# A change to a kernel

A Trainium2 kernel in raw Bass. Each change is traced through the code before it is run; then its result is given, and at the end why.

## The inputs

From the reference program:

~~~python
D_MODEL = 1024
BATCH = 1
SEQ = 512
DEPTH = 1
MOBA_HEADS = 8
MOBA_HEAD_DIM = 64
MOBA_BLOCK = 256
MOBA_TOPK = 3
MOBA_Q_CHUNK = 32
GLA_HEADS = 4
GLA_DK = D_MODEL // 2 // GLA_HEADS
GLA_DV = D_MODEL // GLA_HEADS
GLA_GATE_RANK = 16
GLA_GATE_TAU = 16.0
GLA_CHUNK = 64
T5_BUCKETS = 32
T5_MAX_DIST = 128
D_FF = 4 * D_MODEL
EPS = 1e-6
MOBA_WIDTH = MOBA_HEADS * MOBA_HEAD_DIM
GLA_K_WIDTH = GLA_HEADS * GLA_DK
GLA_V_WIDTH = GLA_HEADS * GLA_DV
IN_SPLIT_SIZES = (MOBA_WIDTH, MOBA_WIDTH, MOBA_WIDTH,
                  GLA_K_WIDTH, GLA_K_WIDTH, GLA_V_WIDTH, GLA_GATE_RANK, GLA_V_WIDTH,
                  D_MODEL, D_MODEL)
IN_SPLIT_POINTS = tuple(sum(IN_SPLIT_SIZES[:i + 1]) for i in range(len(IN_SPLIT_SIZES) - 1))
D_IN = sum(IN_SPLIT_SIZES)
DEPTH_2 = 2
FOX_HEADS = 8
FOX_HEAD_DIM = 64
FOX_WIDTH = FOX_HEADS * FOX_HEAD_DIM
RET_HEADS = 4
RET_HEAD_DIM = 128
RET_WIDTH = RET_HEADS * RET_HEAD_DIM
MIX_WIDTH = FOX_WIDTH + RET_WIDTH
D_FF_2 = 4 * D_MODEL
def setup_inputs(seed=0):
    out = dict(first_inputs(seed))
    for name, value in second_inputs(seed + 1).items():
        if name != "x":
            out[name + "_2"] = value
    return out
def setup_inputs(seed=0):
    import zlib
    import numpy as np
    out = dict(_drawn_inputs(seed))
    spreads = {}
    factors = {'moba_q_norm_g': 8.0,
     'moba_k_norm_g': 8.0,
     'gla_gate_bias': 3.581,
     'gla_out_norm_g': 3.25,
     'ret_gn_g_2': 8.0}
    for name, (base, spread) in spreads.items():
        noise = np.random.default_rng([zlib.crc32(name.encode()), seed]).standard_normal(out[name].shape)
        drawn = base * np.exp(spread * noise) if base else spread * noise
        out[name] = jnp.asarray(drawn.astype(out[name].dtype))
    for name, factor in factors.items():
        out[name] = (out[name] * factor).astype(out[name].dtype)
    return out
~~~

## The kernel

This version passes the check below. Parts that the changes do not touch are left out, as marked.

~~~python
from contextlib import ExitStack
import numpy as np
import concourse.bass as bass
from concourse import mybir
F32 = mybir.dt.float32
F32R = mybir.dt.float32r
BF16 = mybir.dt.bfloat16
U32 = mybir.dt.uint32
ALU = mybir.AluOpType
ACT = mybir.ActivationFunctionType
KB = 1024
S = 512
NEG = -1.0e30
C_ID, C_BLK, C_GM, C_CM, C_COS, C_SIN, C_DEC, C_OH, C_END = 0, 128, 256, 384, 512, 1024, 1536, 3584, 4224
V_G1, V_G2, V_MQ, V_MK, V_GB, V_GO, V_LN1G, V_LN1B, V_LN2G, V_LN2B, V_RG, V_BF, V_T5, V_END = (
    0, 8, 16, 17, 18, 22, 24, 40, 56, 72, 88, 96, 98, 106)
# ... lines 17 to 48 left out
    def __init__(self, handle):
        self.h, self.n = handle, 0
class Queue:
    def __init__(self, sem):
        self.sem, self.ops, self.seen = sem, [], {}
    def op(self, fn, *waits, sem=None, inc=1, signal=True):
        need = {}
        for s, v in flat(waits):
            if v > self.seen.get(s, 0):
                need[s] = max(need.get(s, 0), v)
        self.seen.update(need)
        s = (sem or self.sem) if signal else None
        if s:
            s.n += inc
        self.ops.append((list(need.items()), fn, s, inc))
        return (s, s.n) if s else None
    def run(self, eng):
        for need, fn, s, inc in self.ops:
# ... lines 67 to 69 left out
            if s:
                ins.then_inc(s.h, inc)
def build(nc, xT, w_in, gate_up, w_bm, w_bg, w_out, w_up, w_down, w_in2, w_out2, w_ff1, w_ff2,
          consts, params, out, vrev, cneg):
    ctx = ExitStack()
    with ctx:
        base = -(-nc.sbuf_base // 64) * 64
        def at(name, off_kb, shape, dt=F32):
            return nc.alloc_sbuf_tensor_at(name, shape, dt, offset=base + int(off_kb * KB))
        def sem(name):
            return Sem(ctx.enter_context(nc.semaphore(name)))
        PE, V, A, G, SP = (Queue(sem(n)) for n in ("s_pe", "s_dve", "s_act", "s_pool", "s_sp"))
        s_st = [sem(f"s_stage{i}") for i in range(2)]
        s_whi, s_wlo, s_wpe = sem("s_whi"), sem("s_wlo"), sem("s_wpe")
# ... lines 84 to 88 left out
        g0 = 112
        cst = at("cst", g0, [128, 256])
        ones = at("ones", g0 + 1, [128, 128])
        onec = at("onec", g0 + 1.5, [128, 128])
        onev = at("onev", g0 + 2, [128, 128])
        prm = at("prm", g0 + 2.5, [128, V_END])
# ... lines 95 to 99 left out
        rB = at("rB", g0 + 5, [128, S])
        tB = at("tB", g0 + 7, [128, S])
        accq = at("accq", g0 + 9, [128, S])
        g0 -= 1
        H = at("H", g0 + 12, [128, 8, S])
        ident, blk = cst[:, 0:128], cst[:, 128:256]
        epsc = rcol[:, 8:9]
        eps5 = rcol[:, 9:10]
        rtok = rcol[:, 0:4]
        banks = [ctx.enter_context(nc.psum_tensor(f"ps{i}", [128, 512], F32)) for i in range(8)]
        free = [None] * 8
        def done(*queues):
            return [(q.sem, q.sem.n) for q in queues]
        slabs, pieces = [], []
        def slab(src, k0, k1, c0, c1, kind):
# ... lines 115 to 120 left out
            slabs.append((v, nk, ncol))
            for j, c in enumerate(cuts):
                pieces.append((n, c, j == len(cuts) - 1))
        def cols(src, c0, c1, k0=0, k1=8):
            for c in range(c0, c1, 256):
                slab(src, k0, k1, c, min(c + 256, c1), "T")
# ... lines 127 to 130 left out
        cols(w_in, 0, 1024)
        values(w_in, 1024, 1536)
        cols(w_in, 3584, 3600)
        cols(w_in, 1536, 2560)
        values(w_in, 2560, 3584)
        cols(w_in, 3600, 4624)
        cols(w_in, 4624, 5648)
        cols(w_in, 5648, 6672)
        for c in (0, 512):
            slab(w_bm, 0, 4, c, c + 512, "B")
        cols(w_bg, 0, 1024)
        cols(w_out, 0, 1024)
        for g in range(4):
# ... lines 144 to 152 stand in the diff
            cols(w_out2[L], 0, 1024)
            for g in range(4):
                cols(w_ff1[L], 1024 * g, 1024 * g + 1024)
                cols(w_ff2[L], 0, 1024, 8 * g, 8 * g + 8)
        st_landed, st_free = {}, [None, None]
        w_tok, w_free = {}, [None] * 4
        state = {"slab": 0, "prep": 0, "use": 0, "bank": 0}
        def load_slab():
            n = state["slab"]
            if n == len(slabs):
                return
            state["slab"] += 1
            v, nk, ncol = slabs[n]
            dst = stage[n % 2][:, 0:nk * ncol].rearrange("p (k c) -> p k c", k=nk)
            st_landed[n] = SP.op(lambda e: e.dma_start(dst, v), st_free[n % 2], sem=s_st[n % 2], inc=16)
        def prepare():
            i = state["prep"]
            if i == len(pieces):
                return
            state["prep"] += 1
            n, (k0, k1, c0, c1), last = pieces[i]
            _, nk, ncol = slabs[n]
            src = stage[n % 2][:, 0:nk * ncol].rearrange("p (k c) -> p k c", k=nk)[:, k0:k1, c0:c1]
            size = (k1 - k0) * (c1 - c0)
            hi, lo = (w[i % 4][:, 0:size].rearrange("p (k c) -> p k c", k=k1 - k0) for w in (wh, wl))
            t_hi = A.op(lambda e: e.activation(hi, src, ACT.Copy), st_landed[n], w_free[i % 4], sem=s_whi)
            t_lo = V.op(lambda e: e.tensor_tensor(lo, src, hi.bitcast(F32), ALU.subtract),
                        st_landed[n], t_hi, w_free[i % 4], sem=s_wlo)
            w_tok[i] = (hi, lo, t_hi, t_lo)
# ... lines 182 to 203 stand in the diff
            state["bank"] += 1
            return b
        def gemm(x, nk, evac):
            i, w = piece()
            width = w[0].shape[2]
            for c0 in range(0, width, 128):
                m = min(128, width - c0)
                b = next_bank()
                o = banks[b][0:m, :]
                for k in range(nk):
                    t = product(o, w, k, slice(c0, c0 + m), x, k, k == 0, k == nk - 1, free[b] if k == 0 else None)
                    tick()
                free[b] = evac(o, t)
            w_free[i % 4] = x.free = t
        def gemm_pair(x, evac0, evac1, order=range(8), between=None):
            two = [(piece(), next_bank()) for _ in range(2)]
            for n, k in enumerate(order):
                for (i, w), b in two:
                    t = product(banks[b][:, :], w, k, slice(0, 128), x, k, n == 0, n == 7, free[b] if n == 0 else None)
                    if n == 7:
                        w_free[i % 4] = t
                        x.free = t
                        free[b] = t
                    tick()
            if between:
                between()
            for ((i, w), b), evac in zip(two, (evac0, evac1)):
                free[b] = evac(banks[b][:, :], free[b])
        def gemm_tok(x, evac):
            for q in range(4):
                i, (hi, lo, t_hi, t_lo) = piece()
                for b in range(4):
                    for k in range(2):
                        kk = 2 * q + k
                        sl = slice(128 * b, 128 * b + 128)
# ... lines 239 to 244 left out
                        t = PE.op(lambda e, k=k, kk=kk, sl=sl, o=o, lo=lo: e.matmul(o, x.hi[:, kk, sl], lo[:, k, :],
                                                                                    start=False, stop=(kk == 7)),
                                  t_lo, sem=s_wpe, signal=(k == 1))
# ... lines 248 to 253 left out
        background, pace = [], [0.0, 0.0]
# ... lines 255 to 271 left out
        def spaced(what, n):
            for f in what:
                for _ in range(n):
                    yield
                f()
# ... lines 277 to 279 left out
        def split(x, k, src, t_src, sc=None, after=None):
            hi, lo = x.hi[:, k, :], x.lo[:, k, :]
            if sc is None:
                t1 = A.op(lambda e: e.activation(hi, src, ACT.Copy), t_src, x.free, after)
                t2 = V.op(lambda e: e.tensor_tensor(lo, src, hi.bitcast(F32), ALU.subtract), t1, t_src, x.free, after)
            else:
                t1 = A.op(lambda e: e.activation(hi, src, ACT.Copy, scale=sc), t_src, x.free, after)
                t2 = V.op(lambda e: e.scalar_tensor_tensor(out=lo, in0=src, scalar=sc, in1=hi.bitcast(F32),
                                                           op0=ALU.mult, op1=ALU.subtract), t1, t_src, x.free, after)
            x.t[k] = [t1, t2]
            return [t1, t2]
        s_c = [sem(f"s_load{i}") for i in range(14)]
        xv = xT.rearrange("(k p) t -> p k t", p=128)
        def load_x(k):
            return SP.op(lambda e: e.dma_start(H[:, 2 * k:2 * k + 2, :], xv[:, 2 * k:2 * k + 2, :]),
                         sem=s_c[k], inc=16)
        t_prm = A.op(lambda e: e.dma_start(prm[:, :], params), sem=s_c[4], inc=16)
        t_x = [load_x(0)]
# ... lines 298 to 300 left out
        t_cst = A.op(lambda e: e.dma_start(cst[:, :], consts[:, 0:256]), sem=s_c[5], inc=16)
        cm2 = at("cm2", g0 + 72, [128, 256])
        t_cm2 = A.op(lambda e: e.dma_start(cm2[:, :], consts[:, 256:512]), sem=s_c[11], inc=16)
        oh = at("oh", g0 + 60, [33, 640])
        t_oh = A.op(lambda e: e.dma_start(oh[:, :], consts[0:33, C_OH:C_OH + 640]), sem=s_c[6], inc=16)
        gup = at("gup", g0 + 92, [16, 512])
        t_gup = A.op(lambda e: e.dma_start(gup[:, :], gate_up), sem=s_c[7], inc=16)
# ... lines 308 to 321 left out
        sq = [at("sq0", g0 + 76, [128, S]), at("sq1", g0 + 78, [128, S])]
        def stats(t_in, src, get, tiles, bank, scaled, eps, dst, extra=None):
            t_acc = None
            for n, k in enumerate(tiles):
                s = sq[n % 2]
                t_s = A.op(lambda e, k=k, s=s: e.activation(s[:, :], get(k), ACT.Square), t_in[k], sq_free[n % 2])
                t_m = PE.op(lambda e, s=s, n=n: e.matmul(banks[bank][:, :], scaled, s[:, :], start=(n == 0),
                                                    stop=(n == len(tiles) - 1)), t_s, free[bank] if n == 0 else None,
                            t_const)
                sq_free[n % 2] = t_m
            t = A.op(lambda e: e.activation(tB[:, :], banks[bank][:, :], ACT.Ln, bias=eps), t_m, rb_free[0])
            free[bank] = t
            t = A.op(lambda e: e.activation(dst, tB[:, :], ACT.Exp, scale=-0.5), t, extra)
            rb_free[0] = t
            return t
        sq_free, rb_free = [None, None], [None]
        t_acc = None
# ... lines 339 to 348 left out
        def rms_scale(t_acc, rb_use=None):
            t_m = PE.op(lambda e: e.matmul(banks[4][:, :], onec[:, :], accq[:, :], start=True, stop=True),
                        t_acc, free[4], t_const)
            t = A.op(lambda e: e.activation(tB[:, :], banks[4][:, :], ACT.Ln, bias=epsc), t_m, rb_free[0], t_const)
            free[4] = t
            t = A.op(lambda e: e.activation(rB[:, :], tB[:, :], ACT.Exp, scale=-0.5), t, rb_use)
            rb_free[0] = t
            t_rB[:] = [t]
        t_rB, t_rtok = [], []
# ... lines 358 to 374 left out
        def t5_bias():
# ... lines 376 to 384 left out
            t = SP.op(lambda e: e.dma_start(vrev, many), t, sem=s_c[8], inc=16)
            src = bass.AP(tensor=vrev.tensor, offset=vrev.offset + 127, ap=[[639, 128], [128 * 640, 8], [1, S]])
            return SP.op(lambda e: e.dma_start(E[:, :, :], src), t, t_xread, sem=s_c[9], inc=16)
# ... lines 388 to 485 left out
            def ev(o, t):
                t_qk[j] = to_sb(qk[:, j, :], t_rB)(o, t)
                return t_qk[j]
            return ev
        gemm_pair(P, ev_qk(0), ev_qk(1), between=first_scale)
# ... lines 491 to 518 left out
        pace[0] = 0.56
# ... lines 520 to 522 left out
            def ev(o, t, j=j):
                t_gqk[j] = to_sb(gqk[:, j, :], t_rB)(o, t)
                return t_gqk[j]
# ... lines 526 to 537 left out
        on = at("on", g0 + 60, [128, 8, S])
# ... lines 539 to 557 left out
        def gla():
            last = [tg0, tg1]
            for hd in range(4):
# ... lines 561 to 601 left out
                for n in range(7):
# ... lines 603 to 609 left out
                    else:
                        t_s = V.op(lambda e, n=n, b=b: e.scalar_tensor_tensor(
# ... lines 612 to 647 left out
                for vh in range(2):
                    o = on[:, 2 * hd + vh, :]
                    t2 = V.op(lambda e, o=o, vh=vh: e.scalar_tensor_tensor(
# ... lines 651 to 653 left out
                last = [last, t2, t_s, t_at]
                yield
        background.append(gla())
        pace[0] = 0.62
        t_go, t_gm = [None] * 8, [None] * 8
        for j in range(8):
            def ev(o, t, j=j):
                t_go[j] = V.op(lambda e: e.tensor_tensor(go[:, j, :], o, rB[:, :], ALU.mult), t, t_rB, t_moba)
                return t_go[j]
            gemm(P, 8, ev)
        for j in range(8):
            def ev(o, t, j=j):
                t_gm[j] = V.op(lambda e: e.tensor_tensor(gm[:, j, :], o, rB[:, :], ALU.mult), t, t_rB, t_moba)
                return t_gm[j]
# ... lines 668 to 684 left out
        background.append(spaced([lambda j=j: gate_output(j) for j in range(8)], 3))
        background.append(spaced([lambda j=j: sigmoid_of(gm, j, t_gm) for j in range(8)], 3))
        pace[0] = 1.0
        for j in range(8):
            def ev(o, t, j=j):
                t_gg[j] = V.op(lambda e: e.tensor_tensor(gh[:, j, :], o, rB[:, :], ALU.mult), t, t_gla)
                return t_gg[j]
# ... lines 692 to 694 left out
        background.append(spaced([lambda j=j: sigmoid_of(gg, j, t_gg) for j in range(8)], 1))
        background.append(spaced([lambda j=j: split(P, j, go[:, j, :], t_go[j]) for j in range(8)], 2))
        xr = at("xr", g0 + 60, [128, 8, S])
        t_x = SP.op(lambda e: e.dma_start(xr[:, :, :], xv),
                    done(PE, V, A), sem=s_c[10], inc=16)
        jj = [0]
        def ev_bm(o, t):
            j = jj[0]
            jj[0] += 1
            t_gm[j] = V.op(lambda e: e.tensor_tensor(gm[:, j, :], o, gm[:, j, :], ALU.mult), t, t_gm[j])
            return t_gm[j]
        for _ in range(4):
            gemm(Q, 4, ev_bm)
        finish_background()
        for j in range(8):
            def ev(o, t, j=j):
                t1 = V.op(lambda e: e.tensor_tensor(gg[:, j, :], o, gg[:, j, :], ALU.mult), t, t_gg[j])
                t2 = V.op(lambda e: e.tensor_tensor(gg[:, j, :], gg[:, j, :], gm[:, j, :], ALU.add), t1, t_gm[j])
                t_gg[j] = t2
                return t1
            gemm(P, 8, ev)
            split(Q, j, gg[:, j, :], t_gg[j])
        t_h = [None] * 8
        t_acc = None
        for j in range(8):
            def ev(o, t, j=j):
                t_h[j] = V.op(lambda e: e.tensor_tensor(H[:, j, :], o, xr[:, j, :], ALU.add), t, t_x, Q.t[j])
                return t_h[j]
            gemm(Q, 8, ev)
            split(P, j, H[:, j, :], t_h[j], prm[:, V_G2 + j:V_G2 + j + 1])
            s = sq[j % 2]
            t_s = A.op(lambda e, j=j, s=s: e.activation(s[:, :], H[:, j, :], ACT.Square), t_h[j], sq_free[j % 2])
            if j == 0:
                t_acc = V.op(lambda e: e.tensor_copy(accq[:, :], sq[0][:, :]), t_s, done(PE))
# ... lines 729 to 755 stand in the diff
                                out=H[:, j, :], in0=H[:, j, :], scalar=first, in1=o, op0=ALU.mult, op1=ALU.add),
                                t, t_h[j])
                        else:
                            t_h[j] = V.op(lambda e: e.tensor_tensor(H[:, j, :], H[:, j, :], o, ALU.add), t, t_h[j])
                        return t_h[j]
# ... lines 761 to 792 stand in the diff
        PT = [at(f"x_PT", g0 + 60, [128, 4, S])]
        Cb = [at(f"x_Cb{i}", g0 + 68 + 2 * i, [128, S]) for i in range(2)]
        bi = [at(f"x_bi{i}", g0 + 72 + 2 * i, [128, S]) for i in range(2)]
        rqk = at(f"x_rqk", g0 + 80, [128, 6, S])
        rqk2 = at(f"x_rqk2", 96 + 8 + 4, [128, 2, S])
        rv = at(f"x_rv", 80 + 8, [128, 4, S])
        tab = at(f"x_tab", 96 + 8, [128, 2, S])
        cs = at(f"x_cs", g0 + 92, [8, S])
        ra = at(f"x_ra", g0 + 76, [128, S])
        rb = at(f"x_rb", g0 + 78, [128, S])
        dec = at(f"x_dec", g0 + 28, [128, 4, S])
        IT = at(f"x_IT", g0 + 36, [128, 4, S])
        rg = at(f"x_rg", g0 + 44, [128, 4, S])
        yr = at(f"x_yr", g0 + 52, [128, 4, S])
        sg = at(f"x_sg", g0 + 60, [128, 4, S])
        wk = at(f"x_wk", g0 + 68, [128, S])
        for L in range(2):
            t_ph = done(V, A, PE)
            s_l = [sem(f"s_L{L}_{i}") for i in range(5)]
            s_cb = [sem(f"s_cb{L}_{i}") for i in range(2)]
# ... lines 813 to 829 stand in the diff
            def ev_fl(o, t, L=L):
                t3, t2 = log_sigmoid(o, prm[0:8, V_BF + L:V_BF + L + 1], 8, t, t_ph, t_ph, lsg, lsb)
                box.append(t3)
                return t2
            gemm(P, 8, ev_fl)
            one8 = pS[2][0:8, :]
            t1 = V.op(lambda e: e.memset(one8, 1.0), t_ph)
# ... lines 837 to 842 stand in the diff
            t_cq = V.op(lambda e: e.tensor_copy(stat[:, 96:128], banks[6][:, 0:32]), t1)
            free[6] = t_cq
            pS_free[:], PT_free[:] = [t_cn, t_cn, t_c, t_c], [t_ph, t_ph]
            bias_read[:] = [t_ph, t_ph]
            t_Cb = {}
            cb_read = [None] * 8
            def load_cb(h, L=L):
                src = cneg[L][h:h + 1, :]
                t_Cb[h] = SP.op(lambda e: e.dma_start(Cb[h % 2][:, :], bass.AP(
                    tensor=src.tensor, offset=src.offset, ap=[[0, 128], [1, S]])),
                    t_cn, cb_read[h - 2] if h >= 2 else None, sem=s_cb[h % 2], inc=16)
            load_cb(0)
            load_cb(1)
            def fox_bias(h, i):
# ... lines 857 to 860 left out
                t = G.op(lambda e: e.tensor_scalar(bi[n % 2][:, 0:w], Cb[h % 2][:, 0:w],
                                                   stat[:, 96 + 8 * i + h:97 + 8 * i + h], None, ALU.add),
# ... lines 863 to 866 left out
            def fox_done(j, o, t):
                t1 = A.op(lambda e: e.activation(Q.hi[:, j, :], o, ACT.Copy), t, Q.free)
                t2 = V.op(lambda e: e.tensor_tensor(Q.lo[:, j, :], o, Q.hi[:, j, :].bitcast(F32), ALU.subtract), t1)
# ... lines 870 to 877 left out
            t_r = [None] * 8
            r_free = [t_ph]
            def rdst(j):
                return rqk[:, j, :] if j < 6 else rqk2[:, j - 6, :]
            for j in range(8):
                def ev(o, t, j=j):
                    sc = 1.0 if j < 4 else float(128 ** -0.5)
                    t1 = V.op(lambda e: e.scalar_tensor_tensor(out=ra[:, :], in0=o, scalar=sc, in1=tab[:, 0, :],
                                                               op0=ALU.mult, op1=ALU.mult), t, t_tab, r_free[0])
                    t2 = V.op(lambda e: e.scalar_tensor_tensor(out=rb[0:64, :], in0=o[64:128, :], scalar=sc,
                                                               in1=tab[64:128, 1, :], op0=ALU.mult, op1=ALU.mult),
                              r_free[0])
                    t3 = V.op(lambda e: e.scalar_tensor_tensor(out=rb[64:128, :], in0=o[0:64, :], scalar=sc,
                                                               in1=tab[0:64, 1, :], op0=ALU.mult, op1=ALU.mult))
                    t_r[j] = V.op(lambda e: e.tensor_tensor(rdst(j), ra[:, :], rb[:, :], ALU.add), t1, t3, t_c, Q.free)
                    r_free[0] = t_r[j]
                    return t3
                gemm(P, 8, ev)
            t_rv = [None] * 4
            def ev_rv(b, o, t):
                t_rv[b] = V.op(lambda e: e.tensor_copy(rv[:, b, :], o), t, Q.free)
                return t_rv[b]
            gemm_tok(P, ev_rv)
            finish_background()
            t_fox = [Q.t[3], PT_free, pS_free, free[4:8], bias_read]
# ... lines 903 to 910 stand in the diff
                        w = S - 128 * j
                        b = 4 + j % 2
                        t = PE.op(lambda e, h=h, j=j, b=b, w=w: e.matmul(
                            banks[b][:, 0:w], rdst(4 + h)[:, 128 * j:128 * j + 128], rdst(h)[:, 128 * j:S],
                            start=True, stop=True), t_r[h], t_r[4 + h], free[b])
                        t = V.op(lambda e, h=h, j=j, b=b, w=w: e.tensor_tensor(
                            IT[:, j, 0:w], banks[b][:, 0:w], dec[:, h, 0:w], ALU.mult), t, t_dec, it_free)
# ... lines 918 to 924 stand in the diff
                            banks[6][:, 128 * j:S], rv[:, j, 128 * h:128 * h + 128], IT[:, j, 0:w],
                            start=(j == 0), stop=(j == 3)), t_it, t_rv, free[6])
# ... lines 927 to 956 stand in the diff
                    t_rg[j] = A.op(lambda e: e.activation(rg[:, j, :], o, ACT.Copy), t, t_fox)
                    return t_rg[j]
                gemm(P, 8, ev)
            finish_background()
            t_ret = done(PE, V)
            ts = A.op(lambda e: e.activation(sg[:, :, :], rg[:, :, :], ACT.Sigmoid), t_rg, t_fox)
            for j in range(4):
# ... lines 964 to 992 stand in the diff
        @block.scalar
        def _(e):
            A.run(e)
        @block.vector
        def _(e):
            V.run(e)
        @block.tensor
        def _(e):
            PE.run(e)
def kernel(**inputs):
# ... lines 1003 to 1009 left out
    prm = _np.zeros((128, V_END), _np.float32)
    prm[:, V_G1:V_G1 + 8] = column(a["norm1_g"][0])
    prm[:, V_G2:V_G2 + 8] = column(a["norm2_g"][0])
    for at, name in ((V_MQ, "moba_q_norm_g"), (V_MK, "moba_k_norm_g")):
        prm[0:64, at] = a[name][0]
        prm[64:128, at] = a[name][0]
    prm[:, V_GB:V_GB + 4] = column(a["gla_gate_bias"][0])
    prm[:, V_GO:V_GO + 2] = column(a["gla_out_norm_g"][0])
    for at, name in ((V_LN1G, "ln1_g_2"), (V_LN1B, "ln1_b_2"), (V_LN2G, "ln2_g_2"), (V_LN2B, "ln2_b_2")):
# ... lines 1019 to 1041 left out
~~~

## The check

Each version is built for the chip and then run in the instruction-level simulator with its race detector on. The run must end, and the outputs must be finite and agree with the reference within bounds. A version can fail by a data race, a semaphore race, a deadlock, NaN or inf, wrong values, a read of memory that it has not written, or a refusal by the build. The simulator fills memory that was never written with NaN and refuses most reads of bytes that still belong to an earlier tile.

## Change 1, to the kernel above

~~~diff
--- before.py
+++ after.py
@@ -144,9 +144,10 @@
             cols(w_up, 1024 * g, 1024 * g + 1024)
             cols(w_down, 0, 1024, 8 * g, 8 * g + 8)
         for L in range(2):
-            cols(w_in2[L], 0, 1024)
+            cols(w_in2[L], 0, 256)
+            cols(w_in2[L], 1536, 1544)
+            cols(w_in2[L], 256, 1024)
             values(w_in2[L], 1024, 1536)
-            cols(w_in2[L], 1536, 1544)
             cols(w_in2[L], 1544, 2568)
             values(w_in2[L], 2568, 3080)
             cols(w_in2[L], 3080, 3592)
@@ -182,22 +183,22 @@
             if last:
                 st_free[n % 2] = [t_hi, t_lo]
                 load_slab()
-        def piece():
+        def piece(ahead=3):
             i = state["use"]
             state["use"] += 1
-            while state["prep"] < min(i + 3, len(pieces)):
+            while state["prep"] < min(i + ahead, len(pieces)):
                 prepare()
             return i, w_tok[i]
         class Act:
             def __init__(self, hi, lo):
                 self.hi, self.lo, self.t, self.free = hi, lo, [None] * 8, None
         P, Q = Act(Phi, Plo), Act(Qhi, Qlo)
-        def product(o, w, k, c, x, kx, first, last, *waits):
+        def product(o, w, k, c, x, kx, first, last, *waits, tok=slice(0, S), t_x=None):
             hi, lo, t_hi, t_lo = w
-            PE.op(lambda e: e.matmul(o, hi[:, k, c], x.hi[:, kx, :], start=first, stop=False),
-                  t_hi, x.t[kx], list(waits), signal=False)
-            PE.op(lambda e: e.matmul(o, hi[:, k, c], x.lo[:, kx, :], start=False, stop=False), signal=False)
-            return PE.op(lambda e: e.matmul(o, lo[:, k, c], x.hi[:, kx, :], start=False, stop=last),
+            PE.op(lambda e: e.matmul(o, hi[:, k, c], x.hi[:, kx, tok], start=first, stop=False),
+                  t_hi, t_x or x.t[kx], list(waits), signal=False)
+            PE.op(lambda e: e.matmul(o, hi[:, k, c], x.lo[:, kx, tok], start=False, stop=False), signal=False)
+            return PE.op(lambda e: e.matmul(o, lo[:, k, c], x.hi[:, kx, tok], start=False, stop=last),
                          t_lo, sem=s_wpe, signal=last)
         def next_bank():
             b = state["bank"] % 4
@@ -729,27 +730,29 @@
             else:
                 t_acc = V.op(lambda e, s=s: e.tensor_tensor(accq[:, :], accq[:, :], s[:, :], ALU.add), t_s, t_acc)
             sq_free[j % 2] = t_acc
-        rms_scale(t_acc, done(V))
         rl = [at("rl0", g0 + 28, [128, S]), at("rl1", g0 + 30, [128, S])]
         fq2 = [at("f0", g0 + 32, [128, S]), at("f1", g0 + 34, [128, S])]
-        def ff(scale_tok, first, t_h):
+        def hidden(scale_tok=None):
             t_start = done(PE, V, A)
             rl_free, f_free = [t_start, t_start], [t_start, t_start]
+            def up(j, o, t):
+                r, f = rl[j % 2], fq2[j % 2]
+                if scale_tok is None:
+                    t_r = A.op(lambda e: e.activation(r[:, :], o, ACT.Relu), t, rl_free[j % 2])
+                else:
+                    t_r = V.op(lambda e: e.scalar_tensor_tensor(out=r[:, :], in0=o, scalar=0.0, in1=rB[:, :],
+                                                                op0=ALU.max, op1=ALU.mult),
+                               t, scale_tok, rl_free[j % 2])
+                t = A.op(lambda e: e.activation(f[:, :], r[:, :], ACT.Square), t_r, f_free[j % 2])
+                rl_free[j % 2] = t
+                f_free[j % 2] = split(Q, j, f[:, :], t)
+                return t_r
+            return up
+        def ff(up, first):
             for g in range(4):
-                for j in range(8):
-                    r, f = rl[j % 2], fq2[j % 2]
-                    def ev(o, t, j=j, r=r):
-                        if scale_tok:
-                            return V.op(lambda e: e.scalar_tensor_tensor(out=r[:, :], in0=o, scalar=0.0, in1=rB[:, :],
-                                                                         op0=ALU.max, op1=ALU.mult),
-                                        t, scale_tok, rl_free[j % 2])
-                        return A.op(lambda e: e.activation(r[:, :], o, ACT.Relu), t, rl_free[j % 2])
-                    box = []
-                    gemm(P, 8, lambda o, t: box.append(ev(o, t)) or box[0])
-                    t = A.op(lambda e, r=r, f=f: e.activation(f[:, :], r[:, :], ACT.Square), box[0], f_free[j % 2])
-                    rl_free[j % 2] = t
-                    f_free[j % 2] = split(Q, j, f[:, :], t)
-                for j in range(8):
+                for j in range(2 if g == 0 else 0, 8):
+                    gemm(P, 8, lambda o, t, j=j: up(j, o, t))
+                for j in range(6 if g == 3 else 8):
                     def ev(o, t, j=j, g=g):
                         if first and g == 0:
                             t_h[j] = V.op(lambda e: e.scalar_tensor_tensor(
@@ -761,32 +764,180 @@
                     gemm(Q, 8, ev)
                     if g == 3:
                         yield j
-        for j in ff(t_rB, None, t_h):
+        up1 = hidden(t_rB)
+        gemm_pair(P, lambda o, t: up1(0, o, t), lambda o, t: up1(1, o, t), between=lambda: rms_scale(t_acc, done(V)))
+        for j in ff(up1, None):
+            split(P, j, H[:, j, :], t_h[j])
+        for j in (6, 7):
+            def ev(o, t, j=j):
+                t_h[j] = V.op(lambda e: e.tensor_tensor(H[:, j, :], H[:, j, :], o, ALU.add), t, t_h[j])
+                return t_h[j]
+            gemm(Q, 8, ev)
             split(P, j, H[:, j, :], t_h[j])
         alpha = float(4 ** 0.25)
         d8 = at("d8", g0 + 36, [128, 8, S])
-        def add_mean(j, t):
-            if j == 0:
-                return V.op(lambda e: e.tensor_copy(accq[:, :], H[:, 0, :]), t, done(PE))
-            return V.op(lambda e: e.tensor_tensor(accq[:, :], accq[:, :], H[:, j, :], ALU.add), t)
-        def layernorm(t_h, t_acc, vg, vb, last):
-            t_mu = PE.op(lambda e: e.matmul(banks[4][:, :], onec[:, :], accq[:, :], start=True, stop=True),
-                         t_acc, free[4])
-            td = []
-            d8_free, rb_use = done(PE, V, A), done(V)
+        acc2 = at("acc2", g0 + 70, [128, S])
+        cB = at("cB", g0 + 72, [128, S])
+        muB = at("muB", g0 + 74, [128, S])
+        qB = at("qB", g0 + 52, [128, S])
+        halves = (slice(0, 256), slice(256, 512))
+        class Norm:
+            def __init__(self):
+                self.start = done(PE, V, A)
+                self.acc = self.acc2 = self.t_c = None
+                self.pending, self.n, self.d = [], 0, [self.start] * 8
+            def tile(self, j):
+                if j == 0:
+                    self.acc = V.op(lambda e: e.tensor_copy(accq[:, :], H[:, 0, :]), t_h[0], self.start)
+                else:
+                    self.acc = V.op(lambda e: e.tensor_tensor(accq[:, :], accq[:, :], H[:, j, :], ALU.add),
+                                    t_h[j], self.acc)
+                if j == 1:
+                    background.append(spaced([self.centre], 3))
+                    pace[0] = 1.0
+                for k in {3: (0, 1), 4: (2, 3), 5: (4, 5)}.get(j, ()):
+                    self.deviate(k, slice(0, S))
+            def centre(self):
+                t = PE.op(lambda e: e.matmul(banks[4][:, :], onec[:, :], accq[:, :], start=True, stop=True),
+                          self.acc, free[4])
+                self.t_c = free[4] = A.op(lambda e: e.activation(cB[:, :], banks[4][:, :], ACT.Copy, scale=4.0),
+                                          t, self.start)
+                self.acc = [self.acc, t]
+            def deviate(self, k, sl):
+                t = V.op(lambda e: e.tensor_tensor(d8[:, k, sl], H[:, k, sl], cB[:, sl], ALU.subtract),
+                         t_h[k], self.t_c, self.start)
+                self.d[k] = [self.d[k], t]
+                if k == 0:
+                    self.acc2 = A.op(lambda e: e.activation(acc2[:, sl], d8[:, k, sl], ACT.Square), t, self.start)
+                    self.d[k] = self.acc2
+                    return
+                s = sq[k % 2]
+                t = A.op(lambda e: e.activation(s[:, sl], d8[:, k, sl], ACT.Square), t, sq_free[k % 2])
+                self.d[k] = t
+                self.pending.append((k, sl, s, t))
+                if len(self.pending) > 1:
+                    self.add()
+            def add(self):
+                k, sl, s, t = self.pending.pop(0)
+                self.acc2 = V.op(lambda e: e.tensor_tensor(acc2[:, sl], acc2[:, sl], s[:, sl], ALU.add), t, self.acc2)
+                sq_free[k % 2] = self.acc2
+            def late(self, j, sl):
+                self.acc = V.op(lambda e: e.tensor_tensor(accq[:, sl], accq[:, sl], H[:, j, sl], ALU.add),
+                                t_h[j], self.acc)
+                self.deviate(j, sl)
+            def mean(self, sl):
+                t = PE.op(lambda e: e.matmul(banks[4][:, sl], onec[:, :], accq[:, sl], start=True, stop=True),
+                          self.acc, free[4])
+                t_m = A.op(lambda e: e.activation(muB[:, sl], banks[4][:, sl], ACT.Copy), t, self.start)
+                free[4] = t_m
+                t = V.op(lambda e: e.tensor_tensor(qB[:, sl], muB[:, sl], cB[:, sl], ALU.subtract), t_m, self.start)
+                self.q = A.op(lambda e: e.activation(qB[:, sl], qB[:, sl], ACT.Square), t)
+                for k in range(8):
+                    q = V if k < 3 else G
+                    self.d[k] = q.op(lambda e, k=k: e.tensor_tensor(d8[:, k, sl], H[:, k, sl], muB[:, sl],
+                                                                    ALU.subtract), t_m, t_h[k], self.d[k])
+            def scale(self, sl):
+                t = PE.op(lambda e: e.matmul(banks[5][:, sl], onec[:, :], acc2[:, sl], start=True, stop=True),
+                          self.acc2, free[5])
+                t = V.op(lambda e: e.tensor_tensor(qB[:, sl], banks[5][:, sl], qB[:, sl], ALU.subtract), t, self.q)
+                free[5] = t
+                t = A.op(lambda e: e.activation(tB[:, sl], qB[:, sl], ACT.Ln, bias=eps5), t, rb_free[0])
+                self.r = A.op(lambda e: e.activation(rB[:, sl], tB[:, sl], ACT.Exp, scale=-0.5), t, self.start)
+            def finish(self, k, sl, vg, vb, keep):
+                g, b = prm[:, vg + k:vg + k + 1], prm[:, vb + k:vb + k + 1]
+                t1 = V.op(lambda e: e.tensor_tensor(d8[:, k, sl], d8[:, k, sl], rB[:, sl], ALU.mult),
+                          self.r, self.d[k])
+                th = A.op(lambda e: e.activation(H[:, k, sl], d8[:, k, sl], ACT.Identity, bias=b, scale=g),
+                          t1, self.d[k])
+                if keep:
+                    t2 = A.op(lambda e: e.activation(P.hi[:, k, sl], d8[:, k, sl], ACT.Identity, bias=b, scale=g),
+                              P.free)
+                    t3 = V.op(lambda e: e.tensor_tensor(P.lo[:, k, sl], H[:, k, sl], P.hi[:, k, sl].bitcast(F32),
+                                                        ALU.subtract), th, t2)
+                    return th, [t2, t3]
+                return th, th
+        def last_pair(norm, scale, vg, vb, nxt, out_half=None):
+            two = [(piece(), (next_bank(), 6 + p)) for p in range(2)]
+            def part(p, hf, ks):
+                sl = halves[hf]
+                (i, w), b = two[p][0], two[p][1][hf]
+                for k in ks:
+                    t = product(banks[b][:, sl], w, k, slice(0, 128), Q, k, k == 0, k == 7, free[b], tok=sl)
+                if ks[-1] != 7:
+                    return
+                j = 6 + p
+                if scale:
+                    t1 = V.op(lambda e: e.scalar_tensor_tensor(out=H[:, j, sl], in0=H[:, j, sl], scalar=scale,
+                                                               in1=banks[b][:, sl], op0=ALU.mult, op1=ALU.add),
+                              t, t_h[j])
+                else:
+                    t1 = V.op(lambda e: e.tensor_tensor(H[:, j, sl], H[:, j, sl], banks[b][:, sl], ALU.add),
+                              t, t_h[j])
+                t_h[j] = [t_h[j], t1]
+                free[b] = t1
+                if hf:
+                    w_free[i % 4] = Q.free = t
+                norm.late(j, sl)
+            A_, B_ = halves
+            part(0, 0, range(8))
+            part(1, 0, range(8))
+            norm.add()
+            part(0, 1, range(4))
+            norm.mean(A_)
+            part(0, 1, (4, 5))
+            norm.scale(A_)
+            r_a, d_a = norm.r, list(norm.d)
+            norm.d = [None] * 8
+            part(0, 1, (6, 7))
+            part(1, 1, range(8))
+            def burst_a(ks):
+                keep_d, keep_r = norm.d, norm.r
+                norm.d, norm.r = d_a, r_a
+                for k in ks:
+                    t_f, t = norm.finish(k, A_, vg, vb, nxt is not None)
+                    sub_a[k], fin_a[k] = t, t_f
+                norm.d, norm.r = keep_d, keep_r
+            sub_a, fin_a, sub_b, fin_b = {}, {}, {}, {}
+            burst_a((0, 1, 2, 3))
+            norm.add()
+            if nxt:
+                two = [(piece(1), next_bank()) for _ in range(2)]
+            def head(hf, ks, sub):
+                sl = halves[hf]
+                for k in ks:
+                    for (i, w), b in two:
+                        t = product(banks[b][:, sl], w, k, slice(0, 128), P, k, k == 0, k == 7, free[b],
+                                    tok=sl, t_x=sub[k])
+                        if k == 7 and hf:
+                            w_free[i % 4] = P.free = t
+                            free[b] = t
+            if nxt:
+                head(0, (0, 1), sub_a)
+            norm.mean(B_)
+            burst_a((4, 5))
+            if nxt:
+                head(0, (2, 3), sub_a)
+            norm.scale(B_)
+            burst_a((6, 7))
+            if nxt:
+                head(0, (4, 5, 6, 7), sub_a)
+            else:
+                out_half(0, fin_a)
             for k in range(8):
-                td.append(V.op(lambda e, k=k: e.tensor_tensor(d8[:, k, :], H[:, k, :], banks[4][:, :], ALU.subtract),
-                               t_mu, t_h[k], d8_free))
-            free[4] = td[-1]
-            t_r = stats(td, None, lambda k: d8[:, k, :], list(range(8)), 5, onec[:, :], eps5, rB[:, :], rb_use)
+                fin_b[k], sub_b[k] = norm.finish(k, B_, vg, vb, nxt is not None)
+                if k in (2, 5):
+                    prepare()
+                if nxt is None:
+                    out_half(1, fin_b, k)
             for k in range(8):
-                t1 = V.op(lambda e, k=k: e.tensor_tensor(d8[:, k, :], d8[:, k, :], rB[:, :], ALU.mult), t_r, td[k])
-                g, b = prm[:, vg + k:vg + k + 1], prm[:, vb + k:vb + k + 1]
-                t_h[k] = A.op(lambda e, k=k, g=g, b=b: e.activation(H[:, k, :], d8[:, k, :], ACT.Identity, bias=b,
-                                                                    scale=g), t1, td[k])
-                if not last:
-                    split(P, k, H[:, k, :], t_h[k])
-            return [t_h[7]]
+                t_h[k] = [fin_a[k], fin_b[k]]
+                P.t[k] = [sub_a[k], sub_b[k]]
+            rb_free[0] = norm.r
+            sq_free[:] = [norm.acc2, norm.acc2]
+            if nxt:
+                head(1, range(8), sub_b)
+                for (_, b), ev in zip(two, nxt):
+                    free[b] = ev(banks[b][:, :], free[b])
         fqk = at(f"x_fqk", g0 + 28, [128, 8, S])
         fv = at(f"x_fv", g0 + 44, [128, 4, S])
         pS = [at(f"x_pS{i}", g0 + 52 + 2 * i, [128, S]) for i in range(4)]
@@ -813,17 +964,19 @@
             t_tab = SP.op(lambda e: e.dma_start(tab[:, :, :], consts[:, C_COS:C_COS + 1024].rearrange(
                 "p (a t) -> p a t", a=2)), Q.free, sem=s_l[0], inc=16)
             t_f = [None] * 8
-            for j in range(8):
-                def ev(o, t, j=j):
+            def ev_fqk(j):
+                def ev(o, t):
                     sc = 0.125 if j < 4 else 1.0
                     t_f[j] = A.op(lambda e: e.activation(fqk[:, j, :], o, ACT.Copy, scale=sc), t, t_ph)
                     return t_f[j]
-                gemm(P, 8, ev)
-            t_fv = [None] * 4
-            def ev_fv(b, o, t):
-                t_fv[b] = V.op(lambda e: e.tensor_copy(fv[:, b, :], o), t, t_ph)
-                return t_fv[b]
-            gemm_tok(P, ev_fv)
+                return ev
+            if L == 0:
+                t_ph = done(V, A, PE)
+                gemm_pair(P, ev_fqk(0), ev_fqk(1))
+            else:
+                t_ph = done(V, A, PE)
+                last_pair(norm, None, V_LN2G, V_LN2B, (ev_fqk(0), ev_fqk(1)))
+                t_ph = done(V, A, PE)
             lsg = pS[0][0:8, :]
             lsb = pS[1][0:8, :]
             box = []
@@ -837,6 +990,13 @@
             t_c = V.op(lambda e: e.tensor_tensor_scan(cs[:, :], one8, lsg, 0.0, ALU.mult, ALU.add), t1, box[0])
             t1 = V.op(lambda e: e.tensor_scalar(lsb, cs[:, :], -1.0, None, ALU.mult), t_c)
             t_cn = SP.op(lambda e, L=L: e.dma_start(cneg[L], lsb), t1, sem=s_l[1], inc=16)
+            for j in range(2, 8):
+                gemm(P, 8, ev_fqk(j))
+            t_fv = [None] * 4
+            def ev_fv(b, o, t):
+                t_fv[b] = V.op(lambda e: e.tensor_copy(fv[:, b, :], o), t, t_ph)
+                return t_fv[b]
+            gemm_tok(P, ev_fv)
             for i in range(4):
                 t1 = PE.op(lambda e, i=i: e.transpose(banks[6][:, 8 * i:8 * i + 8], cs[:, 128 * i:128 * i + 128],
                                                       ident[0:8, 0:8]), t_c, free[6])
@@ -903,8 +1063,25 @@
             t_dec = SP.op(lambda e: e.dma_start(dec[:, :, :], consts[:, C_DEC:C_DEC + 2048].rearrange(
                 "p (a t) -> p a t", a=4)), t_fox, sem=s_l[2], inc=16)
             t_y = [None] * 4
+            def normed(h, t_o):
+                t = PE.op(lambda e: e.matmul(banks[7][:, :], ones[:, :], yr[:, h, :], start=True, stop=True),
+                          t_o, free[7])
+                t_d = V.op(lambda e: e.scalar_tensor_tensor(
+                    out=yr[:, h, :], in0=banks[7][:, :], scalar=-1.0 / 128, in1=yr[:, h, :],
+                    op0=ALU.mult, op1=ALU.add), t)
+                free[7] = t_d
+                t = A.op(lambda e: e.activation(wk[:, :], yr[:, h, :], ACT.Square), t_d, t_fox, t_y[h - 1] if h else None)
+                yield
+                t = PE.op(lambda e: e.matmul(banks[7][:, :], ones[:, :], wk[:, :], start=True, stop=True), t, free[7])
+                t = A.op(lambda e: e.activation(wk[:, :], banks[7][:, :], ACT.Ln, bias=eps5, scale=1.0 / 128), t)
+                free[7] = t
+                yield
+                t = A.op(lambda e: e.activation(wk[:, :], wk[:, :], ACT.Exp, scale=-0.5), t)
+                gain = prm[:, V_RG + 4 * L + h:V_RG + 4 * L + h + 1]
+                t_y[h] = V.op(lambda e: e.scalar_tensor_tensor(
+                    out=yr[:, h, :], in0=yr[:, h, :], scalar=gain, in1=wk[:, :], op0=ALU.mult, op1=ALU.mult), t, t_d)
             def retention():
-                it_free, w_free2 = t_fox, t_fox
+                it_free, norm = t_fox, iter(())
                 for h in range(4):
                     t_it = []
                     for j in range(4):
@@ -918,7 +1095,10 @@
                         free[b] = t
                         t_it.append(t)
                         if j % 2:
+                            next(norm, None)
                             yield
+                    next(norm, None)
+                    yield
                     for j in range(4):
                         w = S - 128 * j
                         t = PE.op(lambda e, h=h, j=j, w=w: e.matmul(
@@ -927,30 +1107,13 @@
                     it_free = t
                     t_o = A.op(lambda e, h=h: e.activation(yr[:, h, :], banks[6][:, :], ACT.Copy), t, t_fox)
                     free[6] = t_o
+                    norm = normed(h, t_o)
                     yield
-                    t = PE.op(lambda e, h=h: e.matmul(banks[7][:, :], ones[:, :], yr[:, h, :], start=True, stop=True),
-                              t_o, free[7])
+                for _ in norm:
                     yield
-                    t = V.op(lambda e, h=h: e.scalar_tensor_tensor(
-                        out=yr[:, h, :], in0=banks[7][:, :], scalar=-1.0 / 128, in1=yr[:, h, :],
-                        op0=ALU.mult, op1=ALU.add), t)
-                    free[7] = t
-                    t_d = t
-                    t = A.op(lambda e, h=h: e.activation(wk[:, :], yr[:, h, :], ACT.Square), t, w_free2)
-                    yield
-                    t = PE.op(lambda e: e.matmul(banks[7][:, :], ones[:, :], wk[:, :], start=True, stop=True),
-                              t, free[7])
-                    t = A.op(lambda e: e.activation(wk[:, :], banks[7][:, :], ACT.Ln, bias=eps5, scale=1.0 / 128), t)
-                    free[7] = t
-                    t = A.op(lambda e: e.activation(wk[:, :], wk[:, :], ACT.Exp, scale=-0.5), t)
-                    gain = prm[:, V_RG + 4 * L + h:V_RG + 4 * L + h + 1]
-                    t_y[h] = V.op(lambda e, h=h, gain=gain: e.scalar_tensor_tensor(
-                        out=yr[:, h, :], in0=yr[:, h, :], scalar=gain, in1=wk[:, :], op0=ALU.mult, op1=ALU.mult),
-                        t, t_d)
-                    w_free2 = t_y[h]
                     yield
             background.append(retention())
-            pace[0] = 1.0
+            pace[0] = 0.7
             t_rg = [None] * 4
             for j in range(4):
                 def ev(o, t, j=j):
@@ -964,29 +1127,44 @@
                 t = V.op(lambda e, j=j: e.tensor_tensor(sg[:, j, :], sg[:, j, :], rg[:, j, :], ALU.mult), ts)
                 t = V.op(lambda e, j=j: e.tensor_tensor(sg[:, j, :], sg[:, j, :], yr[:, j, :], ALU.mult), t, t_y[j])
                 split(Q, 4 + j, sg[:, j, :], t, after=t_ret)
-            for j in range(8):
-                def ev(o, t, j=j):
+            def ev_out(j):
+                def ev(o, t):
                     t_h[j] = V.op(lambda e: e.scalar_tensor_tensor(out=H[:, j, :], in0=H[:, j, :], scalar=alpha, in1=o,
                                                                    op0=ALU.mult, op1=ALU.add), t, t_h[j])
                     return t_h[j]
-                gemm(Q, 8, ev)
-                acc_t = add_mean(j, t_h[j])
+                return ev
+            gemm_pair(Q, ev_out(0), ev_out(1))
             sq_free[:] = [done(PE, V), done(PE, V)]
-            layernorm(t_h, acc_t, V_LN1G + 8 * L, V_LN1B + 8 * L, False)
-            for j in ff(None, alpha, t_h):
-                acc_t = add_mean(j, t_h[j])
-            layernorm(t_h, acc_t, V_LN2G + 8 * L, V_LN2B + 8 * L, L == 1)
+            norm = Norm()
+            norm.tile(0)
+            norm.tile(1)
+            for j in range(2, 6):
+                gemm(Q, 8, ev_out(j))
+                norm.tile(j)
+            up = hidden()
+            last_pair(norm, alpha, V_LN1G + 8 * L, V_LN1B + 8 * L,
+                      (lambda o, t: up(0, o, t), lambda o, t: up(1, o, t)))
+            norm = None
+            for j in ff(up, alpha):
+                if norm is None:
+                    sq_free[:] = [done(PE, V), done(PE, V)]
+                    norm = Norm()
+                norm.tile(j)
         s_out = sem("s_out")
-        for k in range(4):
-            t = SP.op(lambda e, k=k: e.dma_start(out.rearrange("(k p) t -> p k t", p=128)[:, 2 * k:2 * k + 2, :],
-                                                 H[:, 2 * k:2 * k + 2, :]), t_h[2 * k + 1], t_h[2 * k],
-                      sem=s_out, inc=16)
+        ov = out.rearrange("(k p) t -> p k t", p=128)
+        def out_half(hf, fin, k=None):
+            ks = (0, 4) if k is None else (k - 1,) if k % 2 else ()
+            n = 4 if k is None else 2
+            for k0 in ks:
+                SP.op(lambda e: e.dma_start(ov[:, k0:k0 + n, halves[hf]], H[:, k0:k0 + n, halves[hf]]),
+                      [fin[j] for j in range(k0, k0 + n)], sem=s_out, inc=16)
+        last_pair(norm, None, V_LN2G + 8, V_LN2B + 8, None, out_half)
         assert state["use"] == len(pieces)
         block = ctx.enter_context(nc.Block())
         @block.sync
         def _(e):
             SP.run(e)
-            e.wait_ge(s_out.h, 64)
+            e.wait_ge(s_out.h, s_out.n)
         @block.gpsimd
         def _(e):
             G.run(e)
~~~

### Trace

1. Hunks in order.
 - Weight order: 256 columns of `w_in2`, then 1536:1544, then 256:1024.
 - `piece(ahead)`; `product` takes `tok` and `t_x`.
 - `ff` is split into `hidden`/`up`; `rms_scale` moves into a `gemm_pair`.
 - `layernorm` becomes class `Norm`, with new SBUF `acc2`, `cB`, `muB`, `qB` at g0+70, +72, +74, +52, using banks 4 and 5. It works together with `last_pair` (banks from `next_bank`, plus 6 and 7).
 - Loop over L: `ev_fqk` goes through `gemm_pair` or `last_pair`; the fqk and fv products move after the forget gate.
 - Retention: `normed` generator, bank 7, pace 0.7.
 - Tail of each layer: `Norm`, `last_pair`, and the output written in halves by `out_half`.

2. Weight order against use. `cols(.., 0, 256)` serves the first two fqk tiles, 1536:1544 serves `gemm(P, 8, ev_fl)`, 256:1024 serves `for j in range(2, 8)`, then `values` serves `gemm_tok`. In `ff`, group 0 starts at j=2 because the pair took 0 and 1, and group 3 stops at 6, leaving 6 and 7 to the explicit gemms or `last_pair`. The order agrees.

3. Do weight slots get overwritten? Say `last_pair` takes pieces i and i+1 with ahead 3, so pieces up to i+3 are prepared. Slot (i+3)%4 is that of piece i-1, whose `w_free` is set. `piece(1)` twice takes i+2 and i+3 and prepares nothing more. The two `prepare()` calls at k=2 and 5 fill the slots of i and i+1, after `w_free[i % 4] = Q.free = t` in `part` with hf=1. This holds.

4. PSUM in `last_pair`. Half A goes to a `next_bank` bank and half B to bank 6 or 7, each a separate group. `head` places half A and later half B of one product in one bank. The second `start` clears the bank's written-bits, but half A's group has already ended and the data stay, as the Trainium skill's PSUM page says. Bank 4 is serialized by `free[4]`, bank 5 by `free[5]`. No fault there.

5. `Norm` dependencies. `norm.d = [None] * 8` before half B: does a GpSimd subtract in `mean(B_)` overwrite d8 half B while its Square still reads it? For k=3..5 the squares are earlier ScalarE ops, and `t_m` is a later ScalarE token on the same counting semaphore. ScalarE is strict FIFO, so the wait on `t_m` counts the squares too. For k=6 and 7, `deviate` sets `self.d[k]` after the reset. Then `finish` waits `self.d[k]`. GpSimd touches only SBUF here, which is legal.

6. Second layer entry, with L=1. The generator `ff(up, alpha)` yields for j=0..5 of group 3, then the next iteration starts. Context lines show the order: first `t_tab = SP.op(lambda e: e.dma_start(tab...), Q.free, sem=s_l[0], inc=16)`, and only then, in the else branch, `last_pair(norm, None, V_LN2G, V_LN2B, (ev_fqk(0), ev_fqk(1)))`. What is `Q.free` at that moment? It is the token of the j=5 product, set by `w_free[i % 4] = x.free = t` in `gemm`. The products for j=6 and 7 are not yet queued, and `last_pair` issues them by `product(banks[b][:, sl], w, k, slice(0, 128), Q, k, ...)` for k=0..7, reading `Q.hi` and `Q.lo`.

7. Does `tab` share bytes with Q? `tab` sits at 96+8 = 104 KiB, length 2·512·4 = 4 KiB, so 104..108. The allocation of `Qhi` and `Qlo` is left out. The printed lines point to 80..96 and 96..112: each is 8·512·4 = 16 KiB, the region at g0 begins near 112, `rv` is at 80+8 and its writer waits `Q.free`, and `rqk2` is at 108 and its writer waits `Q.free`. The wait of `tab` on `Q.free` has the same reason. By that layout `tab` is `Qlo` tiles 4 and 5. The matmuls with k=4 and 5 read `x.lo` there while the DMA writes it. The DMA waits only for j=5 to end, and nothing makes PE wait for `t_tab`. Before the change, all eight products preceded the load; now two follow it. This is an unordered write against a read, and the values of layer 0's last two tiles would be wrong as well.

8. At L=0 the same load precedes `gemm_pair(P, ...)`, and Q was last read by the completed j=7 gemm, whose token is `Q.free`. No overlap in that trip.

9. Output. `Queue.op` stores `fn` and `run` calls it later, at the end of `build`. In `out_half`, `for k0 in ks: SP.op(lambda e: e.dma_start(ov[:, k0:k0 + n, halves[hf]], H[:, k0:k0 + n, ...]), ...)` has no `k0=k0`. The call `out_half(0, fin_a)` has ks=(0, 4), n=4. When run, both lambdas see k0=4. The waits are evaluated at once, so the first DMA waits `fin_a[0..3]` but reads H tiles 4..7 half A, whose writers are `fin_a[4..7]`. Both DMAs also write the same DRAM bytes with no wait between them, and the Trainium skill's DMA page says that the same queue does not order two DMAs. Output tiles 0..3, tokens 0..255, are never written.

10. Calls with an odd k have a one-entry tuple, so k0 is right there. The final wait `s_out.n` = 16·(2+4) = 96 counts all increments, so nothing hangs.

11. Other late names. `part`, `finish`, `add` and `up` are functions whose locals are fixed per call, and `mean` binds `k=k`. `two` is rebound after the last `part`. The operand slices of `product` are evaluated on entry. These close.

12. Retention: `wk` for head h waits `t_y[h - 1]`, and bank 7 follows `free[7]`. `norm` inside `retention` is a local name, distinct from the outer one. The generator is finished by `for _ in norm`. This closes.

13. Weighing. Step 7 rests on a layout that is inferred, and it comes first in time, at the start of layer 1. Step 9 is certain from the printed lines: a DMA reads tiles whose writes it does not await, and two DMAs write the same bytes. Missing output would show only at the final comparison, after the detector has seen the unordered accesses. A deadlock or build refusal has no support. The forecast is a data race.

Verdict before the run: it fails with a data race (chance of passing: 3 in 100).

### Result

The version failed with a data race.

~~~text
RaceCondition: Single-core race (core 0)
WRITE(x_tab_133) without proper synchronization with prior op READ(Qlo_62) which is PE instruction #6320, but this WRITE is only synchronized with PE instructions through #6306. The current op is SDMA packets on HWDGE queue of SP (qSPDynamicHW) engines 0,1,2,3,4,5,6,7,8,9,10,11,12,13,14,15 (#140 on engine 0).
Prior Instruction I-14458 :  PE Matmult out=[dt.float32@ps2_set:[[512, 128], [1, 256]]] in=[dt.float32r@Qlo_62_set+2048:[[4096, 128], [1, 256]], dt.float32r@wh0_51_set+512:[[1024, 128], [1, 128]]] start_tensor_calc=False stop_tensor_calc=False tile_size=(128, 128) tile_position=(0, 0) 
Current Instruction I-545 :  SP DMACopy wait:S[s_wpe]>=304 out=[dt.float32@x_tab_133_set:[[1024, 128], [1, 1024]]] in=[dt.float32@in_consts_set+512:[[4224, 128], [1, 1024]]] queue=qSPDynamicHW mode=Copy oob_is_err=True cce_op=AluOpType.bypass single_packet=False ant_dge_precooked=True  update:S[s_L1_0]+=16
~~~

## Trying a fix

Step 7 found this: the write to `x_tab_133`, raising `s_L1_0`, waits only for `s_wpe>=304`, covering PE through #6306. Read #6320 at `Qlo_62` offset 2048 = 4·512 is `last_pair`'s k=4 product. Step 9's unbound `k0` needs mending too.

~~~diff
--- before.py
+++ after.py
@@ -962,6 +962,4 @@
             s_l = [sem(f"s_L{L}_{i}") for i in range(5)]
             s_cb = [sem(f"s_cb{L}_{i}") for i in range(2)]
-            t_tab = SP.op(lambda e: e.dma_start(tab[:, :, :], consts[:, C_COS:C_COS + 1024].rearrange(
-                "p (a t) -> p a t", a=2)), Q.free, sem=s_l[0], inc=16)
             t_f = [None] * 8
             def ev_fqk(j):
@@ -978,4 +976,6 @@
                 last_pair(norm, None, V_LN2G, V_LN2B, (ev_fqk(0), ev_fqk(1)))
                 t_ph = done(V, A, PE)
+            t_tab = SP.op(lambda e: e.dma_start(tab[:, :, :], consts[:, C_COS:C_COS + 1024].rearrange(
+                "p (a t) -> p a t", a=2)), Q.free, sem=s_l[0], inc=16)
             lsg = pS[0][0:8, :]
             lsb = pS[1][0:8, :]
@@ -1157,5 +1157,5 @@
             n = 4 if k is None else 2
             for k0 in ks:
-                SP.op(lambda e: e.dma_start(ov[:, k0:k0 + n, halves[hf]], H[:, k0:k0 + n, halves[hf]]),
+                SP.op(lambda e, k0=k0: e.dma_start(ov[:, k0:k0 + n, halves[hf]], H[:, k0:k0 + n, halves[hf]]),
                       [fin[j] for j in range(k0, k0 + n)], sem=s_out, inc=16)
         last_pair(norm, None, V_LN2G + 8, V_LN2B + 8, None, out_half)
~~~

After `last_pair`, `Q.free` is the token of its final half-B product, so the load follows every read of Q. The slabs those products need are queued on SP earlier, so the later wait closes no cycle. Binding `k0` gives each output DMA the tiles whose tokens it awaits. No memory or count changes. The remaining risk is a hidden fault in layer 1 or the final normalisation, which the stopped run had not reached. Chance of passing: 85 in 100.

The patched version passed the check.

The run confirms that the two patched places together pass; the patched version was not run on a chip. Moving the load cures the race. In layer 1 the `tab` load now starts only after the last Q product of `last_pair` has ended; the rest of the change is kept. The else branch, right after `last_pair`, with a copy for L=0, would also do. No run tested the `k0=k0` hunk alone.

## Why change 1 failed

The rule comes from the code and the message: a wait token is fixed when `op` is called, so `Q.free` covers only the readers recorded before that call; a reader recorded later is ordered only if some other wait orders it. The earlier kernel recorded all eight down products of the last `ff` group before this line, which protected it.

A chip could be harmed too: engines run independently and nothing orders this DMA after those reads. No run shown produced wrong values.

The trace in hindsight. Steps 6 and 7 decided it. The layout was inferred because the Q allocation is left out; the message's Qlo offset settles it for tile 4.

Step 1 has a false statement: "the fqk and fv products move after the forget gate". fqk 0 and 1 stay before it, through `gemm_pair` or `last_pair`; only j=2..7 and fv move. Step 2 has this right. Step 11's "The operand slices of `product` are evaluated on entry" is true only of `o` and of the index arguments: `hi[:, k, c]` and `x.hi[:, kx, tok]` are sliced when the lambda runs. Those arguments are fixed per call, so its conclusion stands.

Step 9's second fault is real in the code: both deferred lambdas see k0=4. The message does not reach it, and the patched version lacks it because it binds `k0=k0`.

To carry over. When the last readers of a buffer are moved later in a program that captures wait tokens at the call, check every write to its bytes that waits on that buffer's free token and is still recorded before the moved readers, unless another wait orders it after them.
